# Merge stage: tile loads, norm and gating moved one tile further ahead of the output projection and layernorm

A Trainium2 kernel in raw Bass, reviewed for correctness before it was run.

## The reference

~~~python
import math
import jax, jax.numpy as jnp
from jax import lax
import numpy as np
D_MODEL = 1024
BATCH = 1
SEQ = 2048
DEPTH = 1
DEC_BATCH = 8
DEC_SEQ = 8
PAST_LEN = 2048
PAGE_SIZE = 128
N_META = 16
MIX_W = D_MODEL
GDN_DK = 128
GDN_DV = 128
GDN_HEADS = (MIX_W // 2) // GDN_DV
GDN_CHUNK = 64
CONV_W = 4
SB_HEAD_DIM = 64
SB_HEADS = (MIX_W // 2) // SB_HEAD_DIM
SB_BLOCK = 128
SB_BIAS_HI = -4.0
SB_BIAS_LO = -11.0
GDN_QK = GDN_HEADS * GDN_DK
GDN_VW = GDN_HEADS * GDN_DV
CONV_DIM = 2 * GDN_QK + GDN_VW
SB_W = SB_HEADS * SB_HEAD_DIM
PROJ_SIZES = (CONV_DIM, GDN_VW, GDN_HEADS, GDN_HEADS, SB_W, SB_W, SB_W, SB_W)
IN_DIM = CONV_DIM + GDN_VW + 2 * GDN_HEADS + 4 * SB_W
ALPHA = (2 * DEPTH) ** 0.25
BETA_INIT = (8 * DEPTH) ** -0.25
LN_EPS = 1e-5
RMS_EPS = 1e-6
L2_EPS = 1e-6
kernel_name = "hymba_gdn_stickbreak_step"
def _layernorm(x, g, b):
    xf = x.astype(jnp.float32)
    mu = jnp.mean(xf, -1, keepdims=True)
    var = jnp.mean(jnp.square(xf - mu), -1, keepdims=True)
    return (xf - mu) * lax.rsqrt(var + LN_EPS) * g.astype(jnp.float32) + b.astype(jnp.float32)
def _rmsnorm(x, g):
    return x * lax.rsqrt(jnp.mean(x * x, -1, keepdims=True) + RMS_EPS) * g.astype(jnp.float32)
def _l2norm(x):
    return x * lax.rsqrt(jnp.sum(x * x, -1, keepdims=True) + L2_EPS)
def _project(h, w_in):
    p = jnp.einsum('bld,de->ble', h, w_in).astype(jnp.float32)
    splits = [int(s) for s in np.cumsum(PROJ_SIZES)[:-1]]
    return jnp.split(p, splits, axis=-1)
def _causal_conv(x, buf, w):
    L = x.shape[1]
    xx = jnp.concatenate([buf, x], axis=1)
    wf = w.astype(jnp.float32)
    y = sum(xx[:, i:i + L] * wf[i] for i in range(CONV_W))
    return jax.nn.silu(y), xx[:, -(CONV_W - 1):]
def _gdn_qkv(c):
    B, L, _ = c.shape
    q, k, v = jnp.split(c, [GDN_QK, 2 * GDN_QK], axis=-1)
    q = _l2norm(q.reshape(B, L, GDN_HEADS, GDN_DK)) * (GDN_DK ** -0.5)
    k = _l2norm(k.reshape(B, L, GDN_HEADS, GDN_DK))
    v = v.reshape(B, L, GDN_HEADS, GDN_DV)
    return q, k, v
def _gdn_gates(a, b, a_log, dt_bias):
    g = -jnp.exp(a_log.astype(jnp.float32)) * jax.nn.softplus(a + dt_bias.astype(jnp.float32))
    return g, jax.nn.sigmoid(b)
def _gdn_chunked(q, k, v, g, beta, s0, chunk):
    B, L, H, DK = q.shape
    DV = v.shape[-1]
    n = L // chunk
    def blocks(t):
        return jnp.swapaxes(t.reshape((B, n, chunk) + t.shape[2:]), 2, 3)
    q, k, v, beta = blocks(q), blocks(k), blocks(v), blocks(beta)
    g = jnp.cumsum(blocks(g), axis=-1)
    idx = jnp.arange(chunk)
    causal = idx[:, None] >= idx[None, :]
    strict = idx[:, None] > idx[None, :]
    decay = jnp.exp(jnp.where(causal, g[..., :, None] - g[..., None, :], -jnp.inf))
    kb = k * beta[..., None]
    m = jnp.where(strict, jnp.einsum('bnhid,bnhjd->bnhij', kb, k) * decay, 0.0)
    rhs = jnp.concatenate([v * beta[..., None], kb * jnp.exp(g)[..., None]], axis=-1)
    sol = lax.linalg.triangular_solve(m + jnp.eye(chunk, dtype=m.dtype), rhs,
                                      left_side=True, lower=True, unit_diagonal=True)
    u, w = sol[..., :DV], sol[..., DV:]
    qk = jnp.einsum('bnhid,bnhjd->bnhij', q, k) * decay
    qd = q * jnp.exp(g)[..., None]
    gl = g[..., -1]
    kd = k * jnp.exp(gl[..., None] - g)[..., None]
    def step(s, xs):
        u_c, w_c, qk_c, qd_c, kd_c, gl_c = xs
        v_new = u_c - jnp.einsum('bhck,bhkv->bhcv', w_c, s)
        o = jnp.einsum('bhck,bhkv->bhcv', qd_c, s) + jnp.einsum('bhij,bhjv->bhiv', qk_c, v_new)
        s = s * jnp.exp(gl_c)[..., None, None] + jnp.einsum('bhck,bhcv->bhkv', kd_c, v_new)
        return s, o
    xs = tuple(jnp.moveaxis(t, 1, 0) for t in (u, w, qk, qd, kd, gl))
    s, o = lax.scan(step, s0, xs)
    return o.transpose(1, 0, 3, 2, 4).reshape(B, L, H, DV), s
def _sb_block(q, k, v, q_pos, k_pos, bias):
    z = jnp.einsum('bqhd,bkhd->bhqk', q.astype(jnp.float32), k.astype(jnp.float32)) * (SB_HEAD_DIM ** -0.5)
    z = z + bias.astype(jnp.float32)[None, :, None, None]
    vis = k_pos[None, :] < q_pos[:, None]
    log_keep = jnp.where(vis, jax.nn.log_sigmoid(-z), 0.0)
    after = lax.cumsum(log_keep, axis=3, reverse=True) - log_keep
    a = jnp.where(vis, jnp.exp(jax.nn.log_sigmoid(z) + after), 0.0)
    return jnp.einsum('bhqk,bkhd->bqhd', a, v.astype(jnp.float32))
def _merge(h, o_gdn, z_gdn, o_sb, z_sb, gdn_norm_g, w_out, ln_g, ln_b):
    B, L, _ = h.shape
    og = _rmsnorm(o_gdn, gdn_norm_g).reshape(B, L, GDN_VW) * jax.nn.silu(z_gdn)
    osb = o_sb.reshape(B, L, SB_W) * jax.nn.silu(z_sb)
    mix = jnp.einsum('ble,ed->bld', jnp.concatenate([og, osb], axis=-1), w_out.astype(jnp.float32))
    return _layernorm(ALPHA * h.astype(jnp.float32) + mix, ln_g, ln_b).astype(h.dtype)
def _prompt_layer(h, w_in, conv_w, a_log, dt_bias, gdn_norm_g, sb_bias, w_out, ln_g, ln_b):
    B, L, _ = h.shape
    c, zg, a, b, q, k, v, zs = _project(h, w_in)
    c, conv_buf = _causal_conv(c, jnp.zeros((B, CONV_W - 1, CONV_DIM), jnp.float32), conv_w)
    gq, gk, gv = _gdn_qkv(c)
    g, beta = _gdn_gates(a, b, a_log, dt_bias)
    m = N_META
    s0 = jnp.zeros((B, GDN_HEADS, GDN_DK, GDN_DV), jnp.float32)
    o_meta, s1 = _gdn_chunked(gq[:, :m], gk[:, :m], gv[:, :m], g[:, :m], beta[:, :m], s0, m)
    o_real, s2 = _gdn_chunked(gq[:, m:], gk[:, m:], gv[:, m:], g[:, m:], beta[:, m:], s1, GDN_CHUNK)
    o_gdn = jnp.concatenate([o_meta, o_real], axis=1)
    q = q.reshape(B, L, SB_HEADS, SB_HEAD_DIM)
    k = k.reshape(B, L, SB_HEADS, SB_HEAD_DIM)
    v = v.reshape(B, L, SB_HEADS, SB_HEAD_DIM)
    pos = jnp.arange(L, dtype=jnp.int32)
    o_sb_meta = _sb_block(q[:, :m], k[:, :m], v[:, :m], pos[:m], pos[:m], sb_bias)
    n_blk = (L - m) // SB_BLOCK
    qb = jnp.moveaxis(q[:, m:].reshape(B, n_blk, SB_BLOCK, SB_HEADS, SB_HEAD_DIM), 1, 0)
    pb = pos[m:].reshape(n_blk, SB_BLOCK)
    ob = lax.map(lambda t: _sb_block(t[0], k, v, t[1], pos, sb_bias), (qb, pb))
    o_sb_real = jnp.moveaxis(ob, 0, 1).reshape(B, L - m, SB_HEADS, SB_HEAD_DIM)
    o_sb = jnp.concatenate([o_sb_meta, o_sb_real], axis=1)
    y = _merge(h, o_gdn, zg, o_sb, zs, gdn_norm_g, w_out, ln_g, ln_b)
    return y, k.astype(h.dtype), v.astype(h.dtype), s2, conv_buf.astype(h.dtype)
def _sample_layer(h, cache_k, cache_v, page_table, state_gdn, state_conv,
                  w_in, conv_w, a_log, dt_bias, gdn_norm_g, sb_bias, w_out, ln_g, ln_b):
    B, T, _ = h.shape
    c, zg, a, b, q, k, v, zs = _project(h, w_in)
    c, conv_buf = _causal_conv(c, state_conv.astype(jnp.float32), conv_w)
    gq, gk, gv = _gdn_qkv(c)
    g, beta = _gdn_gates(a, b, a_log, dt_bias)
    o_gdn, s_new = _gdn_chunked(gq, gk, gv, g, beta, state_gdn.astype(jnp.float32), T)
    q = q.reshape(B, T, SB_HEADS, SB_HEAD_DIM)
    k = k.reshape(B, T, SB_HEADS, SB_HEAD_DIM)
    v = v.reshape(B, T, SB_HEADS, SB_HEAD_DIM)
    past = page_table.shape[1] * cache_k.shape[1]
    k_pos = jnp.arange(past + T, dtype=jnp.int32)
    q_pos = k_pos[past:]
    def one_seq(t):
        pt, q1, k1, v1 = t
        kk = jnp.concatenate([cache_k[pt].reshape(past, SB_HEADS, SB_HEAD_DIM).astype(jnp.float32), k1], axis=0)
        vv = jnp.concatenate([cache_v[pt].reshape(past, SB_HEADS, SB_HEAD_DIM).astype(jnp.float32), v1], axis=0)
        return _sb_block(q1[None], kk[None], vv[None], q_pos, k_pos, sb_bias)[0]
    o_sb = lax.map(one_seq, (page_table, q, k, v))
    y = _merge(h, o_gdn, zg, o_sb, zs, gdn_norm_g, w_out, ln_g, ln_b)
    return y, k.astype(h.dtype), v.astype(h.dtype), s_new, conv_buf.astype(h.dtype)
def setup_inputs(seed: int = 0) -> dict:
    key = jax.random.key(seed)
    ks = jax.random.split(key, 20)
    nrm = jax.random.normal
    n_pages = PAST_LEN // PAGE_SIZE
    n_phys = (DEC_BATCH * n_pages * 5) // 4
    x_prompt = nrm(ks[0], (BATCH, SEQ, D_MODEL), jnp.float32)
    x_sample = nrm(ks[1], (DEC_BATCH, DEC_SEQ, D_MODEL), jnp.float32)
    cache_k = nrm(ks[2], (DEPTH, n_phys, PAGE_SIZE, SB_HEADS, SB_HEAD_DIM), jnp.float32)
    cache_v = nrm(ks[3], (DEPTH, n_phys, PAGE_SIZE, SB_HEADS, SB_HEAD_DIM), jnp.float32)
    page_table = jax.random.permutation(ks[4], n_phys)[:DEC_BATCH * n_pages].reshape(DEC_BATCH, n_pages).astype(jnp.int32)
    state_gdn = 0.1 * nrm(ks[5], (DEPTH, DEC_BATCH, GDN_HEADS, GDN_DK, GDN_DV), jnp.float32)
    state_conv = nrm(ks[6], (DEPTH, DEC_BATCH, CONV_W - 1, CONV_DIM), jnp.float32)
    meta_tokens = nrm(ks[7], (N_META, D_MODEL), jnp.float32)
    ln_in_g = 1.0 + 0.02 * nrm(ks[8], (D_MODEL,), jnp.float32)
    ln_in_b = 0.02 * nrm(ks[9], (D_MODEL,), jnp.float32)
    w_in = nrm(ks[10], (DEPTH, D_MODEL, IN_DIM), jnp.float32) * (D_MODEL ** -0.5)
    conv_w = nrm(ks[11], (DEPTH, CONV_W, CONV_DIM), jnp.float32) * (CONV_W ** -0.5)
    a_log = jnp.log(jax.random.uniform(ks[12], (DEPTH, GDN_HEADS), jnp.float32, 1.0, 16.0))
    dt = jnp.exp(jax.random.uniform(ks[13], (DEPTH, GDN_HEADS), jnp.float32, math.log(1e-3), math.log(1e-1)))
    dt_bias = dt + jnp.log(-jnp.expm1(-dt))
    gdn_norm_g = 1.0 + 0.02 * nrm(ks[14], (DEPTH, GDN_DV), jnp.float32)
    sb_bias = jnp.broadcast_to(jnp.linspace(SB_BIAS_HI, SB_BIAS_LO, SB_HEADS, dtype=jnp.float32), (DEPTH, SB_HEADS)) \
        + 0.1 * nrm(ks[18], (DEPTH, SB_HEADS), jnp.float32)
    w_out = nrm(ks[15], (DEPTH, MIX_W, D_MODEL), jnp.float32) * (MIX_W ** -0.5) * BETA_INIT
    ln_out_g = 1.0 + 0.02 * nrm(ks[16], (DEPTH, D_MODEL), jnp.float32)
    ln_out_b = 0.02 * nrm(ks[17], (DEPTH, D_MODEL), jnp.float32)
    return {"x_prompt": x_prompt, "x_sample": x_sample, "cache_k": cache_k, "cache_v": cache_v,
            "page_table": page_table, "state_gdn": state_gdn, "state_conv": state_conv,
            "meta_tokens": meta_tokens, "ln_in_g": ln_in_g, "ln_in_b": ln_in_b, "w_in": w_in,
            "conv_w": conv_w, "a_log": a_log, "dt_bias": dt_bias, "gdn_norm_g": gdn_norm_g,
            "sb_bias": sb_bias, "w_out": w_out, "ln_out_g": ln_out_g, "ln_out_b": ln_out_b}
def reference(x_prompt, x_sample, cache_k, cache_v, page_table, state_gdn, state_conv,
              meta_tokens, ln_in_g, ln_in_b, w_in, conv_w, a_log, dt_bias, gdn_norm_g,
              sb_bias, w_out, ln_out_g, ln_out_b):
    B = x_prompt.shape[0]
    meta = jnp.broadcast_to(meta_tokens[None].astype(x_prompt.dtype), (B, N_META, D_MODEL))
    hp = _layernorm(jnp.concatenate([meta, x_prompt], axis=1), ln_in_g, ln_in_b).astype(x_prompt.dtype)
    hs = _layernorm(x_sample, ln_in_g, ln_in_b).astype(x_sample.dtype)
    kp, vp, ksm, vsm, sp, ss, cp, cs = [], [], [], [], [], [], [], []
    for l in range(DEPTH):
        hp, k1, v1, s1, c1 = _prompt_layer(hp, w_in[l], conv_w[l], a_log[l], dt_bias[l], gdn_norm_g[l],
                                           sb_bias[l], w_out[l], ln_out_g[l], ln_out_b[l])
        hs, k2, v2, s2, c2 = _sample_layer(hs, cache_k[l], cache_v[l], page_table, state_gdn[l], state_conv[l],
                                           w_in[l], conv_w[l], a_log[l], dt_bias[l], gdn_norm_g[l],
                                           sb_bias[l], w_out[l], ln_out_g[l], ln_out_b[l])
        kp.append(k1); vp.append(v1); sp.append(s1); cp.append(c1)
        ksm.append(k2); vsm.append(v2); ss.append(s2); cs.append(c2)
    y_prompt = hp[:, N_META:]
    y_sample = hs
    return (y_prompt, y_sample, jnp.stack(kp), jnp.stack(vp), jnp.stack(ksm), jnp.stack(vsm),
            jnp.stack(sp), jnp.stack(ss), jnp.stack(cp), jnp.stack(cs))
_drawn_inputs = setup_inputs
def setup_inputs(seed=0):
    import zlib
    import numpy as np
    out = dict(_drawn_inputs(seed))
    spreads = {}
    factors = {'cache_k': 4.8,
     'cache_v': 3.698,
     'gdn_norm_g': 8.0,
     'sb_bias': 3.453,
     'ln_out_g': 2.86,
     'ln_out_b': 2.874}
    for name, (base, spread) in spreads.items():
        noise = np.random.default_rng([zlib.crc32(name.encode()), seed]).standard_normal(out[name].shape)
        drawn = base * np.exp(spread * noise) if base else spread * noise
        out[name] = __import__('jax').numpy.asarray(drawn.astype(out[name].dtype))
    for name, factor in factors.items():
        out[name] = (out[name] * factor).astype(out[name].dtype)
    return out
~~~

## The kernel before

This version passed the check below.

Parts that the change does not touch are left out, as marked.

~~~python
from contextlib import ExitStack
import numpy as np
import concourse.bass as bass
from concourse import mybir
F32 = mybir.dt.float32
I32 = mybir.dt.int32
ALU = mybir.AluOpType
ACT = mybir.ActivationFunctionType
ds = bass.ds
P = 128
D = 1024
KC = D // P
SEQ, N_META = 2048, 16
SEQS, STEPS = 8, 8
NS = SEQS * STEPS
NT = 1 + SEQ // P
TOK = NT * P
M0 = P - N_META
GH, DK = 4, 128
SH, SD = 8, 64
PAIRS = SH // 2
HALF = 512
CONV = 4
CB = 12
PAGE, PAGES = 128, 16
COL_ZG, COL_AB, COL_Q, COL_K, COL_V, COL_ZS = 1536, 2048, 2056, 2568, 3080, 3592
IN_DIM = 4104
ALPHA = 2.0 ** 0.25
LN_EPS, RMS_EPS, L2_EPS = 1e-5, 1e-6, 1e-6
CHUNKS = [(0, 512), (512, 512), (1024, 512), (1536, 512), (2048, 128)]
START = 1
LEVELS = 7
C_ID, C_UT, C_ONE, C_LM, C_U8, C_MB = 0, P, 2 * P, 3 * P, (3 + LEVELS) * P, (3 + LEVELS) * P + NS
C_MH = C_MB + 112
C_NM = C_MH + 1
C_W = C_NM + P
# ... lines 37 to 48 left out
class Program:
    def __init__(self, nc, io, stack, debug):
# ... lines 51 to 53 left out
        def scratch(name, shape):
            return nc.dram_tensor(name, shape, F32, kind=kind).ap()
# ... lines 56 to 59 left out
        self.ps = stack.enter_context(nc.psum_tensor("ps", [P, 8, 512], F32))
# ... lines 61 to 73 left out
    def sb(self, name, shape, dt=F32, stack=None):
        return (stack or self.stack).enter_context(self.nc.sbuf_tensor(name, shape, dt))
    def sem(self, name):
        self.stage_sems.append(self.nc.alloc_semaphore(name=name))
# ... lines 78 to 89 left out
def setup(p):
    nc, io = p.nc, p.io
    loaded, turned, copied = p.sem("su_loaded"), p.sem("su_turned"), p.sem("su_copied")
    with ExitStack() as st:
# ... lines 94 to 112 left out
        def _(dve):
            dve.wait_ge(turned, START + 1)
            dve.tensor_copy(p.sc[:, :, :].rearrange("p c i -> p (c i)"), p.ps[:, 0, 0:28 * CB]).then_inc(copied, 1)
            dve.tensor_copy(p.lnT[:, :], p.ps[:, 1, 0:16]).then_inc(copied, 1)
            dve.tensor_scalar(p.small[:, 16:24], p.small[:, 8:16], -1.0, None, ALU.mult).then_inc(copied, 1)
            dve.wait_ge(copied, START + 3)
def token_major(p, hT):
# ... lines 120 to 134 left out
    with ExitStack() as st:
# ... lines 136 to 148 left out
        def _(sp):
            def load(t, b):
                sp.wait_ge(normed, START + t - 1)
                sp.dma_start(xin[:, b, :], io["x_prompt"][0, ds((t - 1) * P, P), :]).then_inc(x_loaded[b], 16)
            def store(t, b):
                sp.wait_ge(shifted, START + t + 1)
                sp.dma_start(p.h_rows[ds(t, 1)].rearrange("a p d -> (a p) d"), hg[:, :]).then_inc(h_stored, 16)
# ... lines 156 to 209 left out
        def _(dve):
            def norm(t, b, loaded):
# ... lines 212 to 219 left out
                dve.wait_ge(stats, START + 3 * t + 3)
                dve.tensor_scalar(mv[:, 2:3], mv[:, 1:2], LN_EPS, None, ALU.add).then_inc(centred, 1)
                dve.wait_ge(rooted, START + t + 1)
                if not (isinstance(t, int) and t == 0):
# ... lines 224 to 267 left out
        def _(act):
            def evacuate(t, b):
                act.wait_ge(turned, START + t + 1)
                first = isinstance(t, int) and t == 0
# ... lines 272 to 304 left out
def channel_major(p, hT):
# ... lines 306 to 313 left out
    with ExitStack() as st:
# ... lines 315 to 322 left out
        COLS = (0, 512, 1024)
        STEPS_N = 4 + 4
        @block.sync
        def _(sp):
            def load(h, k):
                sp.dma_start(wc[k][:, :, :], w[:, :, ds(h * P + COLS[k], P)]).then_inc(w_in[k], 16)
            def store(h, k):
                done = stored
                if k < 2:
# ... lines 332 to 349 left out
        def _(pe):
# ... lines 351 to 360 left out
            def sums(h, k):
                pe.wait_ge(squared, START + 2 * h + k + 1)
                for ci, (c0, n) in enumerate(CHUNKS):
                    pe.wait_ge(rooted, START + 10 * h + 5 * k + max(ci - 2, 0))
                    pe.matmul(ps[:, 5 + ci % 3, 0:n], p.ones, sq[:, c0:c0 + n], start=True, stop=True).then_inc(summed, 1)
            with pe.Fori(0, GH) as h:
                for k in range(3):
                    products(h, k)
# ... lines 369 to 371 left out
        def _(act):
            def evacuate(h, k):
                for ci, (c0, n) in enumerate(CHUNKS):
                    act.wait_ge(acc, START + 15 * h + 5 * k + ci + 1)
# ... lines 376 to 389 left out
            act.wait_ge(epsd, START + 2)
            with act.Fori(0, GH) as h:
                evacuate(h, 0)
                evacuate(h, 1)
                swish(h, 0)
                swish(h, 1)
                evacuate(h, 2)
                root(h, 0)
                root(h, 1)
                swish(h, 2)
        @block.vector
        def _(dve):
# ... lines 402 to 406 left out
            def convolve(h, k):
# ... lines 408 to 419 left out
                for i in range(CONV):
                    src, srcs = pre[k][:, M0 - 3 + i:TOK - 3 + i], xs[:, :, i:i + STEPS]
                    if i == 0:
                        dve.tensor_scalar(y[k][:, M0:TOK], src, wt[i], None, ALU.mult).then_inc(conv, 1)
                        dve.tensor_scalar(ys, srcs, wt[i], None, ALU.mult).then_inc(conv, 1)
                    else:
                        dve.wait_ge(conv, START + 8 * n + 2 * i)
# ... lines 427 to 430 left out
            def scale(h, k):
# ... lines 432 to 434 left out
                dve.tensor_tensor(y[k][:, :], y[k][:, :], nrm[:, :], ALU.mult).then_inc(scaled, 1)
            with dve.Fori(0, GH) as h:
                convolve(h, 0)
                convolve(h, 1)
# ... lines 439 to 442 left out
        def _(pool):
            pool.wait_ge(zeroed, START + 3)
            def square(h, k):
# ... lines 446 to 450 left out
                pool.tensor_tensor(sq[:, :], y[k][:, :], y[k][:, :], ALU.mult).then_inc(squared, 1)
            with pool.Fori(0, GH) as h:
                square(h, 0)
                square(h, 1)
def attention_heads(p, hT):
# ... lines 456 to 462 left out
    with ExitStack() as st:
# ... lines 464 to 468 left out
        def _(sp):
            def load(h, k):
                sp.dma_start(wc[k][:, :, :], w[:, :, ds(h * P + (COL_Q, COL_K)[k], P)]).then_inc(w_in[k], 16)
            def store(h):
                sp.wait_ge(evac, START + 10 * h + 10)
                sp.dma_start(p.chan[ds(h + 12, 1)].rearrange("a p n -> (a p) n"), y[0][:, :]).then_inc(stored, 16)
# ... lines 475 to 480 left out
            for k in range(2):
                load(0, k)
            with sp.Fori(0, PAIRS - 1) as h:
                for k in range(2):
                    sp.wait_ge(acc, START + 10 * h + 5 * (k + 1))
                    load(h + 1, k)
                store(h)
            store(PAIRS - 1)
            sp.wait_ge(stored, START + 16 * 8)
            sp.wait_ge(k_stored, START + 48 * 4)
        @block.tensor
        def _(pe):
            with pe.Fori(0, PAIRS) as h:
                for k in range(2):
                    pe.wait_ge(w_in[k], START + 16 * h + 16)
# ... lines 496 to 507 left out
        def _(act):
            with act.Fori(0, PAIRS) as h:
                for k in range(2):
                    for ci, (c0, n) in enumerate(CHUNKS):
# ... lines 512 to 517 left out
        def _(dve):
            with dve.Fori(0, PAIRS) as h:
                for g, n in groups:
                    dve.wait_ge(turned, START + 5 * h + g + 1)
# ... lines 522 to 524 left out
def delta_gates(p):
# ... lines 526 to 528 left out
    with ExitStack() as st:
# ... lines 530 to 535 left out
        def _(dve):
# ... lines 537 to 539 left out
            dve.wait_ge(d, START + 3)
            dve.tensor_scalar(ax[:, :, :], x[:, :, :], -1.0, None, ALU.mult).then_inc(d, 1)
            dve.wait_ge(d, START + 4)
            dve.tensor_tensor(ax[:, :, :], ax[:, :, :], x[:, :, :], ALU.max).then_inc(d, 1)
            dve.wait_ge(a, START + 4)
            dve.scalar_tensor_tensor(out=sp[:, :, :], in0=x[:, :, :], scalar=0.0, in1=sp[:, :, :], op0=ALU.max, op1=ALU.add).then_inc(d, 1)
            dve.tensor_scalar(eb[:, :, :], eb[:, :, :], 1.0, None, ALU.add).then_inc(d, 1)
            dve.wait_ge(d, START + 7)
            dve.scalar_tensor_tensor(out=p.g[:, :, :], in0=sp[:, :, :], scalar=-1.0, in1=ea[:, :].unsqueeze(1).broadcast_to(shape), op0=ALU.mult, op1=ALU.mult).then_inc(d, 1)
# ... lines 549 to 551 left out
            dve.wait_ge(d, START + 10)
            dve.tensor_scalar(p.g[:, 0, :], p.g[:, 0, :], before[:, 0:1], None, ALU.mult).then_inc(d, 1)
            dve.wait_ge(d, START + 11)
        @block.scalar
# ... lines 556 to 562 left out
def delta_net(p):
# ... lines 564 to 571 left out
    LV = 2 * (LEVELS - 1)
    G_BANK, K_BANK, Q_BANK, KS_BANK, VN_BANK, O_BANK = range(6)
    def heads(bank, h=None, n=P):
        v = ps[:, bank, :].rearrange("p (h n) -> p h n", h=GH)
        return v if h is None else v[:, h, :]
    with ExitStack() as st:
        def sb(name, shape=(P, GH, P)):
            return p.sb(name, list(shape), stack=st)
        ld = [sb(f"d_ld{b}", (P, 12, P)) for b in range(2)]
        kE, qE, QK, kd, vt, Ub = ([sb(f"d_{n}{b}") for b in range(2)] for n in ("kE", "qE", "QK", "kd", "vt", "Ub"))
        last = [sb(f"d_last{b}", (P, GH)) for b in range(2)]
        gB, dif, E1, E2, EG, A = (sb("d_" + n) for n in ("gB", "dif", "E1", "E2", "EG", "A"))
        ML = sb("d_ML", (P, LEVELS, GH, P))
        UT = [sb(f"d_UT{g}", (P, 2, 2, P)) for g in range(2)]
# ... lines 586 to 590 left out
        block = p.block(st)
        def once_per_turn(eng, t, what, value):
            if not isinstance(t, int) or value > 0:
                eng.wait_ge(s[what], START + value)
        @block.sync
        def _(sp):
            sp.wait_ge(s["zeroed_d"], START + 2)
            sp.dma_start(ld[0][:, :, M0:P], chan[:, :, M0:P]).then_inc(loaded[0], 16)
            sp.dma_start(ld[1][:, :, :], chan[:, :, P:2 * P]).then_inc(loaded[1], 16)
            def load(t, b):
                sp.wait_ge(s["kv_turned"], START + t - 1)
                sp.wait_ge(s["scaled_by_G"], START + t - 1)
                sp.dma_start(ld[b][:, :, :], chan[:, :, ds(t * P, P)]).then_inc(loaded[b], 16)
            def store(t):
                sp.wait_ge(s["o_ready"], START + t + 1)
                sp.dma_start(p.o_rows[ds(t, 1)].rearrange("a p n -> (a p) n")[:, 0:HALF],
                             ob[:, :, :].rearrange("p h n -> p (h n)")).then_inc(s["o_stored"], 16)
            with sp.Fori(0, (NT - 1) // 2 - 1) as i:
                load(2 * i + 2, 0)
                store(2 * i)
                load(2 * i + 3, 1)
                store(2 * i + 1)
            load(NT - 1, 0)
            for t in (NT - 3, NT - 2, NT - 1):
                store(t)
            sp.wait_ge(s["state"], START + NT + 1)
            sp.dma_start(p.io["gdn_prompt"][0, 0].rearrange("h k v -> k h v"), S[:, :, :]).then_inc(s["s_stored"], 16)
# ... lines 618 to 620 left out
        def _(pe):
            def begin(t, b, ld_count):
# ... lines 623 to 630 left out
                for h in range(GH):
                    m = pe.matmul(heads(K_BANK, h), ld[b][:, GH + h, :], ld[b][:, GH + h, :], start=True, stop=True)
                m.then_inc(s["kk_acc"], 1)
                pe.wait_ge(s["G_col"], START + t + 1)
                for h in range(GH):
                    m = pe.matmul(heads(Q_BANK, h), ld[b][:, GH + h, :], ld[b][:, h, :], start=True, stop=True)
                m.then_inc(s["qk_acc"], 1)
            def turn(t, b):
                pe.wait_ge(s["A_ready"], START + t + 1)
                pe.wait_ge(s["qk_ready"], START + t + 1)
                for h in range(GH):
                    pe.transpose(heads(K_BANK, h), ld[b][:, GH + h, :], p.ident)
                    m = pe.transpose(heads(Q_BANK, h), ld[b][:, 2 * GH + h, :], p.ident)
                m.then_inc(s["kv_turned"], 1)
            def turn_m0(t):
# ... lines 646 to 685 left out
            def outputs(t, b):
# ... lines 687 to 690 left out
                m.then_inc(s["o_acc"], 1)
            def prepare(t, b, ld_count, state=None):
                begin(t, b, ld_count)
                if state:
# ... lines 695 to 710 left out
            prepare(0, 0, 16)
            with pe.Fori(0, (NT - 1) // 2) as i:
                prepare(2 * i + 1, 1, 16 * i + 16, (2 * i, 0))
                prepare(2 * i + 2, 0, 16 * i + 32, (2 * i + 1, 1))
# ... lines 715 to 718 left out
        def _(dve):
# ... lines 720 to 726 left out
            def decays(t):
# ... lines 728 to 731 left out
                dve.wait_ge(s["G_diff"], START + t + 1)
                dve.tensor_scalar(E1[:, :, :], dif[:, :, :], 0.0, None, ALU.max).then_inc(s["G_clamped"], 1)
                once_per_turn(dve, t, "E2_masked", t)
                dve.tensor_scalar(E2[:, :, :], dif[:, :, :], 0.0, None, ALU.min).then_inc(s["G_clamped"], 1)
            def products(t, b):
                dve.wait_ge(s["decays"], START + t + 1)
# ... lines 738 to 774 left out
            def state_update(t, b):
# ... lines 776 to 779 left out
                m.then_inc(s["state"], 1)
            def prepare(t, b, state=None):
                spread(t)
                decays(t)
# ... lines 784 to 792 left out
            prepare(0, 0)
            with dve.Fori(0, (NT - 1) // 2) as i:
                prepare(2 * i + 1, 1, (2 * i, 0))
                prepare(2 * i + 2, 0, (2 * i + 1, 1))
# ... lines 797 to 799 left out
        def _(act):
# ... lines 801 to 819 left out
            def outputs(t):
                act.wait_ge(s["o_acc"], START + t + 1)
                act.wait_ge(s["o_stored"], START + 16 * t)
                act.activation(ob[:, :, :], heads(O_BANK), ACT.Copy).then_inc(s["o_ready"], 1)
            def prepare(t, b, state=None):
                decays(t, b)
                values(t, b)
                if state is not None:
                    state_vn(state)
                level(t, 1)
                if state is not None:
                    outputs(state)
                for l in range(2, LEVELS):
                    level(t, l)
            prepare(0, 0)
            with act.Fori(0, (NT - 1) // 2) as i:
                prepare(2 * i + 1, 1, 2 * i)
                prepare(2 * i + 2, 0, 2 * i + 1)
# ... lines 838 to 840 left out
        def _(pool):
            def prepare(t, b, ld_count):
# ... lines 843 to 845 left out
                for l in range(LEVELS):
                    mask = p.con[:, C_LM + l * P:C_LM + (l + 1) * P].unsqueeze(1).broadcast_to(bc)
                    pool.tensor_tensor(ML[:, l, :, :], A[:, :, :], mask, ALU.mult).then_inc(s["levels_masked"], 1)
                    if l == 2:
                        if not isinstance(t, int) or t >= 2:
                            pool.wait_ge(s["o_acc"], START + t - 1)
                        pool.wait_ge(loaded[b], START + ld_count)
                        pool.tensor_tensor(kE[b][:, :, :], ld[b][:, GH:2 * GH, :], EG[:, :, :], ALU.mult)
                        pool.tensor_tensor(qE[b][:, :, :], ld[b][:, 0:GH, :], EG[:, :, :], ALU.mult).then_inc(s["scaled_by_G"], 1)
            pool.memset(ld[0][:, :, 0:M0], 0.0).then_inc(s["zeroed_d"], 1)
            pool.wait_ge(s["zeroed_d"], START + 1)
            pool.memset(ob[:, :, :], 0.0).then_inc(s["zeroed_d"], 1)
            prepare(0, 0, 16)
            with pool.Fori(0, (NT - 1) // 2) as i:
                prepare(2 * i + 1, 1, 16 * i + 16)
                prepare(2 * i + 2, 0, 16 * i + 32)
# ... lines 862 to 883 left out
def sample_delta(p):
# ... lines 885 to 893 left out
    with ExitStack() as st:
        def sb(name, *shape):
            return p.sb("e_" + name, list(shape), stack=st)
        ld, S = sb("ld", P, 12, NS), sb("S", P, SEQS, GH, P)
        gB, Gc = sb("gB", NS, GH, P), sb("Gc", NS, GH)
        dif, E1, E2, A = (sb(n, NS, GH, NS) for n in ("dif", "E1", "E2", "A"))
# ... lines 900 to 912 left out
        def _(sp):
            sp.dma_start(ld[:, :, :], p.chan[0:12].rearrange("c p n -> p c n")[:, :, 0:NS]).then_inc(s["loaded"], 16)
            sp.dma_start(S[:, :, :, :].rearrange("p b h n -> p (b h) n"), p.io["state_gdn"][0].rearrange("b h k v -> k (b h) v")).then_inc(s["loaded"], 16)
            sp.wait_ge(s["o_ready"], START + 1)
# ... lines 917 to 921 left out
        def _(pe):
# ... lines 923 to 927 left out
            for h in range(GH):
                pe.matmul(b64(2)[:, h, :], ld[:, GH + h, :], ld[:, GH + h, :], start=True, stop=True)
                m = pe.matmul(b64(3)[:, h, :], ld[:, GH + h, :], ld[:, h, :], start=True, stop=True)
            m.then_inc(s["kk_acc"], 1)
            for h in range(GH):
                m = pe.transpose(b128(4)[:, h, :], ld[:, GH + h, :], p.ident)
            m.then_inc(s["k_turned"], 1)
            pe.wait_ge(s["masked"], START + 3)
# ... lines 936 to 984 left out
        def _(dve):
# ... lines 986 to 991 left out
            dve.wait_ge(s["dif"], START + 1)
            dve.tensor_scalar(E1[:, :, :], dif[:, :, :], 0.0, None, ALU.max).then_inc(s["clamped"], 1)
            dve.tensor_scalar(E2[:, :, :], dif[:, :, :], 0.0, None, ALU.min).then_inc(s["clamped"], 1)
            dve.wait_ge(s["decays"], START + 3)
            dve.wait_ge(s["kk_acc"], START + 1)
# ... lines 997 to 1009 left out
            dve.wait_ge(s["ks_acc"], START + 1)
            dve.tensor_tensor(rhsT[:, :, :], ld[:, 2 * GH:3 * GH, :], c64(6), ALU.subtract).then_inc(s["rhsT_ready"], 1)
            dve.wait_ge(s["UT_acc"], START + 1)
            dve.tensor_tensor(T[:, :, :], T[:, :, :], b64(3), ALU.subtract)
# ... lines 1014 to 1044 left out
        def _(pool):
            pool.wait_ge(s["decays"], START + 3)
            pool.tensor_tensor(E2[:, :, :], E2[:, :, :], u8.unsqueeze(1).broadcast_to(bc), ALU.mult).then_inc(s["E2_masked"], 1)
            pool.wait_ge(s["loaded"], START + 32)
            pool.tensor_tensor(kE[:, :, :], ld[:, GH:2 * GH, :], EG[:, :, :], ALU.mult).then_inc(s["scaled"], 1)
            pool.tensor_tensor(qE[:, :, :], ld[:, 0:GH, :], EG[:, :, :], ALU.mult).then_inc(s["scaled"], 1)
            pool.wait_ge(s["A_ready"], START + 1)
            for l in range(3):
                mask = p.con[0:NS, C_LM + l * P:C_LM + l * P + NS].unsqueeze(1).broadcast_to(bc)
                pool.tensor_tensor(ML[:, l, :, :], A[:, :, :], mask, ALU.mult).then_inc(s["masked"], 1)
ROWS = SEQ // P
LAG = 3
RING = 4
# ... lines 1058 to 1062 left out
def prompt_attention(p):
    nc, ps = p.nc, p.ps
    W = TOK
# ... lines 1066 to 1069 left out
    NPC, NG = first_piece[-1], first_group[-1]
# ... lines 1071 to 1076 left out
    with ExitStack() as st:
# ... lines 1078 to 1087 left out
        Z_BANK, T_BANK, O_BANK = 0, 4, 7
        L = N_META + SEQ
        SCAN_AT = 2
        AHEAD = 2
        def pair_columns(h):
            return ds(SD * h, P)
        def at_row(h, r):
            return (h, r) if r >= 0 else (h - 1, r + ROWS)
        def wait(eng, sem, n):
            if not isinstance(n, int) or n > 0:
                eng.wait_ge(sem, START + n)
        def over_heads(eng, step, flush):
            for r in range(ROWS):
                step(0, r)
            with eng.Fori(1, SH) as h:
                for r in range(ROWS):
                    step(h, r)
# ... lines 1105 to 1107 left out
        def _(sp):
            sp.wait_ge(filled, START + 1)
            sp.dma_start(v[M0:P, 0, 0:HALF], p.io["v_prompt"][0, 0, 0:N_META].rearrange("l h d -> l (h d)")).then_inc(v_loaded, 16)
            sp.dma_start(v[:, 1:, 0:HALF], p.io["v_prompt"][0, 0, N_META:].rearrange("(t p) h d -> p t (h d)", p=P)).then_inc(v_loaded, 16)
            def load(h, pair, half):
                wait(sp, z_acc, NPC * h)
                sp.dma_start(q[0:SD, :], p.chan[ds(pair + 12, 1), half * SD:half * SD + SD, P:TOK].rearrange("a p n -> (a p) n")).then_inc(qk_loaded, 16)
                sp.dma_start(k[0:SD, :], p.chan[ds(pair + 16, 1), half * SD:half * SD + SD, M0:TOK].rearrange("a p n -> (a p) n")).then_inc(qk_loaded, 16)
            def store(h):
                sp.wait_ge(o_copied, START + ROWS * (h + 1))
                sp.dma_start(p.o_rows[1:, :, ds(HALF + SD * h, SD)].rearrange("t p n -> p t n"), ob[:, :, :]).then_inc(o_stored, 16)
            load(0, 0, 0)
            load(1, 0, 1)
            store(0)
            with sp.Fori(1, PAIRS) as j:
                load(2 * j, j, 0)
                store(2 * j - 1)
                load(2 * j + 1, j, 1)
                store(2 * j)
            store(SH - 1)
            sp.wait_ge(o_stored, START + 16 * SH)
        @block.tensor
        def _(pe):
# ... lines 1131 to 1163 left out
            def values(h, r, g):
# ... lines 1165 to 1172 left out
                m.then_inc(av_done, 1)
            def second(h, r):
                for g in range(groups[r]):
                    n = first_group[r] + g
# ... lines 1177 to 1182 left out
            def step(h, r):
                scores(h, r)
                if not isinstance(h, int) or r >= LAG:
                    second(*at_row(h, r - LAG))
            pe.wait_ge(v_loaded, START + 32)
            over_heads(pe, step, second)
        @block.scalar
        def _(act):
            def gates(h, r):
                off = L - pieces[r][-1][1]
                for i, (c0, c1) in enumerate(pieces[r]):
# ... lines 1194 to 1202 left out
                    act.activation(a[r % RING][:, M0 + off + c0:M0 + off + c1], z, ACT.Sigmoid, scale=SD ** -0.5).then_inc(z_read, 1)
            over_heads(act, gates, lambda h, r: None)
        @block.vector
        def _(dve):
            def scan(h, r):
# ... lines 1208 to 1211 left out
                dve.tensor_tensor_scan(out[:, ::-1], src[:, ::-1], src[:, ::-1], 1.0, ALU.mult, ALU.bypass).then_inc(scanned, 1)
            def second(h, r, late):
                for g in range(groups[r]):
                    if g == min(SCAN_AT, groups[r] - 1):
# ... lines 1216 to 1225 left out
            def bias_row(h):
                wait(dve, z_acc, NPC * h)
                dve.tensor_scalar(k[SD:SD + 1, :], ones[SD:SD + 1, :], p.small[SD:SD + 1, ds(h + 8, 1)], None, ALU.mult).then_inc(ready, 1)
            def step(h, r):
                def late():
# ... lines 1231 to 1234 left out
                if not isinstance(h, int) or r >= LAG:
                    second(*at_row(h, r - LAG), late)
                else:
                    late()
            def flush(h, r):
                second(h, r, lambda: scan(h, ROWS - 1) if r == ROWS - LAG else None)
            dve.memset(v[:, 0, :], 0.0)
            dve.memset(v[:, 1:, HALF:HALF + SD], 0.0)
# ... lines 1243 to 1254 left out
        def _(pool):
            def step(h, r):
# ... lines 1257 to 1259 left out
                pool.tensor_tensor(w, w, x[r % 2][:, L - n + 1:L + 1], ALU.mult).then_inc(weighed, 1)
            over_heads(pool, step, lambda h, r: None)
def sample_attention(p):
    nc, ps = p.nc, p.ps
    GP = 4
    G = PAGES // GP
    PAST = PAGE * PAGES
    L = PAST + NS
    N_BANK, O_BANK, Z_BANK = 6, 7, 4
# ... lines 1269 to 1275 left out
    with ExitStack() as st:
# ... lines 1277 to 1291 left out
        def _(sp):
# ... lines 1293 to 1298 left out
            sp.wait_ge(table, START + 16)
            with sp.Fori(0, SEQS // 2) as it:
                for g in range(G):
                    for s in range(2):
                        n = 2 * g + s
                        with sp.Fori(0, GP) as j:
                            page = sp.value_load(pages[0:1, ds(2 * PAGES * it + PAGES * s + GP * g + j, 1)], min_val=0, max_val=p.n_phys - 1)
                            sp.wait_ge(av_done, START + 2 * it)
# ... lines 1307 to 1315 left out
        def _(pe):
            with pe.Fori(0, SEQS // 2) as it:
                def evacuated(n):
                    pe.wait_ge(kT_act, START + 2 * n)
# ... lines 1320 to 1370 left out
        def _(act):
# ... lines 1372 to 1374 left out
            def gates(it, g, c0, w):
# ... lines 1376 to 1381 left out
                act.activation(a[:, c0:c0 + w], z, ACT.Sigmoid, scale=SD ** -0.5, bias=bias[:, 0:1]).then_inc(gated, 1)
            with act.Fori(0, SEQS // 2) as it:
                for g in range(G):
                    for s in range(2):
# ... lines 1386 to 1404 left out
        def _(dve):
# ... lines 1406 to 1409 left out
            dve.wait_ge(once, START + 16 * (3 + 2 * SH))
            with dve.Fori(0, SEQS // 2) as it:
                dve.wait_ge(z_acc, START + 10 * it)
                for s in range(2):
# ... lines 1414 to 1444 left out
def merge(p):
    nc, io, ps = p.nc, p.io, p.ps
    loaded, g_once = [p.sem("m_even_loaded"), p.sem("m_odd_loaded")], p.sem("m_rows_loaded")
    rows_once = p.sem("m_out_rows_loaded")
    h_loaded = [p.sem("m_h_even_loaded"), p.sem("m_h_odd_loaded")]
    names = ("once", "zeroed", "squares", "mean_sq", "rms", "gated", "mixed", "turned", "mT_ready", "y_acc", "summed",
             "stats", "var", "rstd", "normed", "gained", "biased", "junked")
    s = {n: p.sem("m_" + n) for n in names}
    stored = [p.sem("y_even_stored"), p.sem("y_odd_stored")]
    with ExitStack() as st:
        def sb(name, *shape):
            return p.sb("m_" + name, list(shape), stack=st)
        w = sb("w", P, KC, D)
        gn, lng, lnb = sb("gn", P, DK), sb("lng", P, D), sb("lnb", P, D)
        o, gt, hh, mix, yb = ([sb(f"{n}{b}", P, D) for b in range(2)] for n in ("o", "gt", "hh", "mix", "yb"))
        mT = [sb(f"mT{b}", P, KC, P) for b in range(2)]
        junk, ss, rs = sb("junk", P, GH, DK), sb("ss", P, 4), sb("rs", P, 4)
        st6, mv = sb("st6", P, 2, 6), sb("mv", P, 4)
        block = p.block(st)
        def after(eng, sem, n):
            if not isinstance(n, int) or n > 0:
                eng.wait_ge(sem, START + n)
        @block.sync
        def _(sp):
            def load(t, b):
                if not isinstance(t, int) or t >= 2:
                    sp.wait_ge(s["mixed"], START + t - 1)
                for dst, src in ((o[b], p.o_rows), (gt[b], p.gates)):
                    sp.dma_start(dst[:, :], src[ds(t, 1)].rearrange("a p d -> (a p) d")).then_inc(loaded[b], 16)
            def load_h(t, b):
                if not isinstance(t, int) or t >= 2:
                    sp.wait_ge(s["summed"], START + t - 1)
                sp.dma_start(hh[b][:, :], p.h_rows[ds(t, 1)].rearrange("a p d -> (a p) d")).then_inc(h_loaded[b], 16)
            def store(t, b):
                sp.wait_ge(s["biased"], START + t + 1)
                sp.dma_start(io["y_prompt"][0, ds((t - 1) * P, P), :], yb[b][:, :]).then_inc(stored[b], 16)
            sp.wait_ge(s["zeroed"], START + 1)
            sp.dma_start(o[0][0:NS, :], p.o_rows[0][0:NS, :]).then_inc(loaded[0], 16)
            sp.dma_start(gt[0][:, :], p.gates[0]).then_inc(loaded[0], 16)
            sp.dma_start(gn[:, :], row(io["gdn_norm_g"][0])).then_inc(g_once, 16)
            load(1, 1)
            sp.dma_start(w[:, 0:KC // 2, :], io["w_out"][0].rearrange("(c p) n -> p c n", p=P)[:, 0:KC // 2, :]).then_inc(s["once"], 16)
            sp.dma_start(w[:, KC // 2:KC, :], io["w_out"][0].rearrange("(c p) n -> p c n", p=P)[:, KC // 2:KC, :]).then_inc(s["once"], 16)
            load_h(0, 0)
            sp.dma_start(lng[:, :], row(io["ln_out_g"][0])).then_inc(rows_once, 16)
            sp.dma_start(lnb[:, :], row(io["ln_out_b"][0])).then_inc(rows_once, 16)
            load(2, 0)
            load_h(1, 1)
            sp.wait_ge(s["biased"], START + 1)
            sp.dma_start(io["y_sample"].rearrange("b t d -> (b t) d"), yb[0][0:NS, :]).then_inc(stored[0], 16)
            with sp.Fori(0, (NT - 1) // 2 - 1) as i:
                load(2 * i + 3, 1)
                load_h(2 * i + 2, 0)
                store(2 * i + 1, 1)
                load(2 * i + 4, 0)
                load_h(2 * i + 3, 1)
                store(2 * i + 2, 0)
            load_h(NT - 1, 0)
            store(NT - 2, 1)
            store(NT - 1, 0)
            sp.wait_ge(stored[0], START + 16 * (NT // 2 + 1))
            sp.wait_ge(stored[1], START + 16 * (NT // 2))
        @block.tensor
        def _(pe):
            def turn(t, b):
                pe.wait_ge(s["mixed"], START + t + 1)
                after(pe, s["mT_ready"], t)
                for c in range(KC):
                    m = pe.transpose(ps[:, c // 4, (c % 4) * P:(c % 4 + 1) * P], mix[b][:, c * P:(c + 1) * P], p.ident)
                m.then_inc(s["turned"], 1)
            def products(t, b):
                pe.wait_ge(s["mT_ready"], START + t + 1)
                if not isinstance(t, int) or t >= 2:
                    pe.wait_ge(s["summed"], START + t)
                for f in range(2):
                    for c in range(KC):
                        m = pe.matmul(ps[:, 2 + 2 * b + f, :], mT[b][:, c, :], w[:, c, 512 * f:512 * f + 512], start=(c == 0), stop=(c == KC - 1))
                m.then_inc(s["y_acc"], 1)
            turn(0, 0)
            pe.wait_ge(s["once"], START + 32)
            with pe.Fori(0, (NT - 1) // 2) as i:
                turn(2 * i + 1, 1)
                products(2 * i, 0)
                turn(2 * i + 2, 0)
                products(2 * i + 1, 1)
            products(NT - 1, 0)
        def pipelined(eng, first, second):
            first(0, 0, 32)
            with eng.Fori(0, (NT - 1) // 2) as i:
                first(2 * i + 1, 1, 32 * i + 32)
                second(2 * i, 0, 16 * i)
                first(2 * i + 2, 0, 32 * i + 64)
                second(2 * i + 1, 1, 16 * i)
            second(NT - 1, 0, 16 * (NT // 2))
        @block.scalar
        def _(act):
            def first(t, b, ld):
                act.wait_ge(loaded[b], START + ld)
                after(act, s["rms"], t)
                for h in range(GH):
                    m = act.activation(junk[:, h, :], o[b][:, h * DK:(h + 1) * DK], ACT.Square, accum_out=ss[:, h:h + 1])
                m.then_inc(s["squares"], 1)
                act.wait_ge(s["turned"], START + t + 1)
                if not isinstance(t, int) or t >= 2:
                    act.wait_ge(s["y_acc"], START + t - 1)
                for f in range(2):
                    m = act.activation(mT[b][:, 4 * f:4 * f + 4, :].rearrange("p c n -> p (c n)"), ps[:, f, :], ACT.Copy)
                m.then_inc(s["mT_ready"], 1)
            pipelined(act, first, lambda t, b, n: None)
        @block.vector
        def _(dve):
            def first(t, b, ld):
                dve.wait_ge(s["squares"], START + t + 1)
                dve.tensor_scalar(rs[:, :], ss[:, :], 1.0 / DK, RMS_EPS, ALU.mult, ALU.add).then_inc(s["mean_sq"], 1)
                dve.wait_ge(s["rms"], START + t + 1)
                dve.wait_ge(s["gated"], START + t + 1)
                if not isinstance(t, int) or t >= 2:
                    dve.wait_ge(s["turned"], START + t - 1)
                for h in range(GH):
                    c = slice(h * DK, (h + 1) * DK)
                    dve.scalar_tensor_tensor(out=mix[b][:, c], in0=o[b][:, c], scalar=rs[:, h:h + 1], in1=gt[b][:, c], op0=ALU.mult, op1=ALU.mult)
                dve.tensor_tensor(mix[b][:, HALF:D], o[b][:, HALF:D], gt[b][:, HALF:D], ALU.mult).then_inc(s["mixed"], 1)
            def second(t, b, before):
                dve.wait_ge(s["y_acc"], START + t + 1)
                if not isinstance(t, int) or t >= 2:
                    dve.wait_ge(stored[b], START + before)
                dve.wait_ge(h_loaded[b], START + before + 16)
                for f in range(2):
                    c = slice(512 * f, 512 * f + 512)
                    dve.scalar_tensor_tensor(out=yb[b][:, c], in0=hh[b][:, c], scalar=ALPHA, in1=ps[:, 2 + 2 * b + f, :], op0=ALU.mult, op1=ALU.add).then_inc(s["junked"], 1)
                dve.wait_ge(s["junked"], START + 2 * t + 2)
                dve.tensor_copy(mv[:, 3:4], yb[b][:, 0:1]).then_inc(s["summed"], 1)
                dve.bn_stats(st6[:, 0, :], yb[b][:, 0:512]).then_inc(s["stats"], 1)
                dve.bn_stats(st6[:, 1, :], yb[b][:, 512:1024]).then_inc(s["stats"], 1)
                dve.wait_ge(s["stats"], START + 3 * t + 2)
                dve.tensor_copy(mv[:, 2:3], st6[:, 1, 0:1])
                dve.bn_aggr(mv[:, 0:2], st6[:, :, :].rearrange("p a b -> p (a b)")).then_inc(s["stats"], 1)
                dve.wait_ge(s["stats"], START + 3 * t + 3)
                dve.tensor_scalar(mv[:, 2:3], mv[:, 1:2], LN_EPS, None, ALU.add).then_inc(s["var"], 1)
                dve.wait_ge(s["rstd"], START + t + 1)
                dve.tensor_scalar(yb[b][:, :], yb[b][:, :], mv[:, 0:1], mv[:, 3:4], ALU.subtract, ALU.mult).then_inc(s["normed"], 1)
            pipelined(dve, first, second)
        @block.gpsimd
        def _(pool):
            pool.memset(o[0][NS:P, :], 0.0).then_inc(s["zeroed"], 1)
            pool.wait_ge(g_once, START + 16)
            def first(t, b, ld):
                pool.wait_ge(s["mean_sq"], START + t + 1)
                pool.tensor_tensor(rs[:, :], rs[:, :], p.con[:, C_MH:C_MH + 1].broadcast_to([P, 4]), ALU.pow).then_inc(s["rms"], 1)
                pool.wait_ge(loaded[b], START + ld)
                v = gt[b][:, 0:HALF].rearrange("p (h n) -> p h n", h=GH)
                pool.tensor_tensor(v, v, gn[:, :].unsqueeze(1).broadcast_to([P, GH, DK]), ALU.mult).then_inc(s["gated"], 1)
            def second(t, b, before):
                pool.wait_ge(s["var"], START + t + 1)
                pool.tensor_tensor(mv[:, 3:4], mv[:, 2:3], p.con[:, C_MH:C_MH + 1], ALU.pow).then_inc(s["rstd"], 1)
# ... lines 1600 to 1603 left out
                pool.tensor_tensor(yb[b][:, :], yb[b][:, :], lnb[:, :], ALU.add).then_inc(s["biased"], 1)
            pipelined(pool, first, second)
def build(nc, io, debug=False, stages=99):
    with ExitStack() as stack:
# ... lines 1608 to 1621 left out
_INS = ["x_prompt", "x_sample", "cache_k", "cache_v", "page_table", "state_gdn", "state_conv", "meta_tokens",
        "ln_in_g", "ln_in_b", "w_in", "conv_w", "a_log", "dt_bias", "gdn_norm_g", "sb_bias", "w_out", "ln_out_g", "ln_out_b"]
_OUTS = [("y_prompt", (1, SEQ, D)), ("y_sample", (SEQS, STEPS, D)),
# ... lines 1625 to 1628 left out
def kernel(**inputs):
# ... lines 1630 to 1638 left out
    for name, a in arrays.items():
        io[name] = nc.dram_tensor(name, a.shape, _mybir.dt.from_np(a.dtype), kind="ExternalInput").ap()
    for name, shape in _OUTS:
        io[name] = nc.dram_tensor(name, shape, F32, kind="ExternalOutput").ap()
# ... lines 1643 to 1646 left out
~~~

## The change

The merge stage gates each token tile, multiplies it by `w_out`, adds the scaled residual and normalises it. The change lets the front half (squares, RMS factor, gating) run two tiles ahead of the back half instead of one. ScalarE's work is split into `squares` and `evacuate`, so the next tile's statistics no longer wait for the current tile's transposes. The sync queue issues `load` and `load_h` earlier to feed the deeper pipeline, with prologues and tails peeled to match.

~~~diff
--- before.py
+++ after.py
@@ -1487,20 +1487,26 @@
             sp.dma_start(w[:, KC // 2:KC, :], io["w_out"][0].rearrange("(c p) n -> p c n", p=P)[:, KC // 2:KC, :]).then_inc(s["once"], 16)
             load_h(0, 0)
             sp.dma_start(lng[:, :], row(io["ln_out_g"][0])).then_inc(rows_once, 16)
             sp.dma_start(lnb[:, :], row(io["ln_out_b"][0])).then_inc(rows_once, 16)
+            load_h(1, 1)
             load(2, 0)
-            load_h(1, 1)
+            load(3, 1)
+            load(4, 0)
+            load_h(2, 0)
             sp.wait_ge(s["biased"], START + 1)
             sp.dma_start(io["y_sample"].rearrange("b t d -> (b t) d"), yb[0][0:NS, :]).then_inc(stored[0], 16)
-            with sp.Fori(0, (NT - 1) // 2 - 1) as i:
-                load(2 * i + 3, 1)
-                load_h(2 * i + 2, 0)
+            with sp.Fori(0, (NT - 5) // 2) as i:
+                load(2 * i + 5, 1)
+                load_h(2 * i + 3, 1)
                 store(2 * i + 1, 1)
-                load(2 * i + 4, 0)
-                load_h(2 * i + 3, 1)
+                load(2 * i + 6, 0)
+                load_h(2 * i + 4, 0)
                 store(2 * i + 2, 0)
+            load_h(NT - 2, 1)
+            store(NT - 4, 1)
             load_h(NT - 1, 0)
+            store(NT - 3, 0)
             store(NT - 2, 1)
             store(NT - 1, 0)
             sp.wait_ge(stored[0], START + 16 * (NT // 2 + 1))
             sp.wait_ge(stored[1], START + 16 * (NT // 2))
@@ -1529,29 +1535,44 @@
                 products(2 * i + 1, 1)
             products(NT - 1, 0)
         def pipelined(eng, first, second):
             first(0, 0, 32)
-            with eng.Fori(0, (NT - 1) // 2) as i:
-                first(2 * i + 1, 1, 32 * i + 32)
+            first(1, 1, 32)
+            with eng.Fori(0, (NT - 3) // 2) as i:
+                first(2 * i + 2, 0, 32 * i + 64)
                 second(2 * i, 0, 16 * i)
-                first(2 * i + 2, 0, 32 * i + 64)
+                first(2 * i + 3, 1, 32 * i + 64)
                 second(2 * i + 1, 1, 16 * i)
-            second(NT - 1, 0, 16 * (NT // 2))
+            first(NT - 1, 0, 16 * (NT + 1))
+            second(NT - 3, 0, 8 * (NT - 3))
+            second(NT - 2, 1, 8 * (NT - 3))
+            second(NT - 1, 0, 8 * (NT - 1))
         @block.scalar
         def _(act):
-            def first(t, b, ld):
+            def squares(t, b, ld):
                 act.wait_ge(loaded[b], START + ld)
                 after(act, s["rms"], t)
                 for h in range(GH):
                     m = act.activation(junk[:, h, :], o[b][:, h * DK:(h + 1) * DK], ACT.Square, accum_out=ss[:, h:h + 1])
                 m.then_inc(s["squares"], 1)
+            def evacuate(t, b):
                 act.wait_ge(s["turned"], START + t + 1)
                 if not isinstance(t, int) or t >= 2:
                     act.wait_ge(s["y_acc"], START + t - 1)
                 for f in range(2):
                     m = act.activation(mT[b][:, 4 * f:4 * f + 4, :].rearrange("p c n -> p (c n)"), ps[:, f, :], ACT.Copy)
                 m.then_inc(s["mT_ready"], 1)
-            pipelined(act, first, lambda t, b, n: None)
+            squares(0, 0, 32)
+            squares(1, 1, 32)
+            evacuate(0, 0)
+            with act.Fori(0, (NT - 3) // 2) as i:
+                squares(2 * i + 2, 0, 32 * i + 64)
+                evacuate(2 * i + 1, 1)
+                squares(2 * i + 3, 1, 32 * i + 64)
+                evacuate(2 * i + 2, 0)
+            squares(NT - 1, 0, 16 * (NT + 1))
+            evacuate(NT - 2, 1)
+            evacuate(NT - 1, 0)
         @block.vector
         def _(dve):
             def first(t, b, ld):
                 dve.wait_ge(s["squares"], START + t + 1)
~~~

## The check

The check is the build for the chip, then a run in the instruction-level simulator with its race detector on. The run must end, and the outputs must be finite and agree with the reference within bounds. The ways it can end:

A. it passes
B. a data race: two accesses to the same memory (SBUF, PSUM or DRAM) that nothing orders, a PSUM bank conflict among them
C. a semaphore race: a wait that different increments can meet, or an increment or clear that is not ordered with a wait and can change what the wait sees
D. deadlock or hang: instructions wait on each other for ever, whether the build finds the cycle, the simulator stops, or the run times out
E. NaN or inf turns up in an output or on the way
F. wrong values: finite, but they differ from the reference by more than the check allows
G. a read of memory that was never written or still holds another tile's data, or an access out of bounds
H. the build refuses the kernel: no space, an operand or instruction that the hardware rules do not allow, or a check of the builder such as low-precision accumulation
I. the chip stops the program with an error

## The review, before the run

Here NT = 17, so the tiles are 0 to 16.

**Coverage**
- Sync loads 0–4 in the prologue, then `2*i+5` and `2*i+6` over 6 trips, giving 5–16.
- `load_h` covers 0–2, then 3–14, then 15 and 16.
- Stores cover the sample rows, 1–12 in the loop, then 13, 14, 15, 16.
- `pipelined` runs `first` on 0, 1, 2–15, 16 and `second` on 0–13, 14, 15, 16. ScalarE's two halves each cover 0–16. Nothing is skipped or repeated.

**DMA counts**
- `first(2*i+3, 1, 32*i+64)`: at i=0, tiles 1 and 3 give 64. Tile 16 is the ninth even tile, 288 = `16 * (NT + 1)`.
- `second(14)` waits `stored[0]` 112: the sample store plus 2–12 is seven stores. `second(15)` waits `stored[1]` 112: 1–13 is seven. `second(16)` waits 128 stored and 144 in `h_loaded[0]`, nine loads.
- The closing waits of 144 and 128 match nine and eight stores.
- Each new load on a parity semaphore is issued only after that parity's previous tile was consumed, so partial increments cannot mix.

**Buffer reuse**
- `o`, `gt`: `load(t)` waits `mixed` ≥ t−1, so `first(t-2)` is done. That step had itself waited on `squares` and `gated`.
- `hh`: `load_h(t)` waits `summed` ≥ t−1, raised after the `junked` wait.
- `mix`: `first(t)` waits `turned` ≥ t−1. Tiles 0 and 1 are fresh.
- `ss`, `junk`: `squares(t)` keeps `after(act, s["rms"], t)`. `rms` follows `mean_sq`, which follows the previous squares.
- `mT`: `evacuate(t)` waits `y_acc` ≥ t−1. Banks 0–1: `turn(t)` waits `mT_ready` ≥ t.
- Banks 2–5: products wait `summed` ≥ t, which is stricter than needed.
- `yb`: `second(t)` waits for the same-parity store.
- `mv`, `st6`: `second` stays in ascending order, so `3 * t` and `2 * t` still count correctly. In the tail, three `second` calls run back to back; `junked`, `stats` and `rstd` separate their uses.

**Deadlock**
- Start: `load(4,0)` needs `first(2)`, which needs `squares(2)`. That follows `evacuate(0)`, which needs `turn(0)` and only `first(0)`.
- `load_h(2,0)` needs `second(0)`, which needs `products(0)`, then `turn(1)`, then `first(1)`. All inputs are already issued.
- Steady state: `products(t)` needs `second(t-1)`, which follows `first(t+1)`. PE's own `turn(t+1)` already needs that.
- In sync trip i, `load(2*i+5)` needs `first(2*i+3)`, whose data was issued one trip earlier (or in the prologue). `load_h(2*i+3)` needs `second(2*i+1)`, whose residual was issued just as early.
- Tail: `load_h(16)` needs `second(14)`, after `first(16)`. `load(16)` was issued in the last trip.

**Least trusted place: the single `rs`**
Before, `squares(t)` followed the evacuation of t−1. The wait on `squares` therefore proved that the `rs` reads of `first(t-1)` had finished. Now `squares(1)` needs only `rms` ≥ 1.

VectorE's `tensor_scalar(rs[:, :], ss[:, :], ...)` in `first(1)` is thus behind the `scalar=rs[:, h:h + 1]` reads of `first(0)` by program order alone. The same holds from `first(1)` to `first(2)`. From there a `second` with its `junked` self-wait stands between.

This is write-after-read on one in-order engine. The stale case that the Trainium skill ("VectorE: DVE Perf Modes") measures is read-after-write. Pool's in-place `pow` waits for the new `mean_sq`, which completes after the old reads. It should hold unless the detector demands a semaphore even here.

**Numerics, space and bounds**
No arithmetic or tile shape changes. The largest index is 2·5+6 = 16, in range. Every buffer is still written before it is read.

Chances: A 67%, B 19%, C 4%, D 5%, E 1%, F 2%, G 1%, H 1%, I 0%.

Forecast: A

## The result

The version failed with a data race.

~~~text
RaceCondition: Single-core race (core 0)
WRITE(m_rs) without proper synchronization with prior op READ(m_rs) which is DVE instruction #1752, but this WRITE is only synchronized with DVE instructions through #1751.
Prior Instruction I-7940 : DVE TensorScalarPtr wait:S[m_gated]>=2 out=[dt.float32@m_mix0_set:[[1024, 128], [1, 128]]] in=[dt.float32@m_o0_set:[[1024, 128], [1, 128]], dt.float32@m_rs_set:[[4, 128], [1, 1]], dt.float32@m_gt0_set:[[1024, 128], [1, 128]]] op0=AluOpType.mult reverse0=False op1=AluOpType.mult reverse1=False apply_transpose=False is_tensor_scalar_addr=False is_scalar_tensor_tensor=True is_tensor_tensor_scan=False negate_second_output=False 
Current Instruction I-7946 : DVE TensorScalarPtr wait:S[m_squares]>=3 out=[dt.float32@m_rs_set:[[4, 128], [1, 4]]] in=[dt.float32@m_ss_set:[[4, 128], [1, 4]], 0.0078125, 0.000001] op0=AluOpType.mult reverse0=False op1=AluOpType.add reverse1=False apply_transpose=False is_tensor_scalar_addr=False is_scalar_tensor_tensor=False is_tensor_tensor_scan=False negate_second_output=False  update:S[m_mean_sq]++1
~~~

## The repair

A later version passed the same check. Against the failing version:

~~~diff
--- before.py
+++ after.py
@@ -1570,18 +1570,19 @@
                 squares(2 * i + 3, 1, 32 * i + 64)
                 evacuate(2 * i + 2, 0)
             squares(NT - 1, 0, 16 * (NT + 1))
             evacuate(NT - 2, 1)
             evacuate(NT - 1, 0)
         @block.vector
         def _(dve):
             def first(t, b, ld):
                 dve.wait_ge(s["squares"], START + t + 1)
+                after(dve, s["mixed"], t)
                 dve.tensor_scalar(rs[:, :], ss[:, :], 1.0 / DK, RMS_EPS, ALU.mult, ALU.add).then_inc(s["mean_sq"], 1)
                 dve.wait_ge(s["rms"], START + t + 1)
                 dve.wait_ge(s["gated"], START + t + 1)
                 if not isinstance(t, int) or t >= 2:
                     dve.wait_ge(s["turned"], START + t - 1)
                 for h in range(GH):
                     c = slice(h * DK, (h + 1) * DK)
                     dve.scalar_tensor_tensor(out=mix[b][:, c], in0=o[b][:, c], scalar=rs[:, h:h + 1], in1=gt[b][:, c], op0=ALU.mult, op1=ALU.mult)
                 dve.tensor_tensor(mix[b][:, HALF:D], o[b][:, HALF:D], gt[b][:, HALF:D], ALU.mult).then_inc(s["mixed"], 1)
~~~

## Why

**The fault.** `rs` is a single buffer of four columns. In `first(t)` on VectorE it is written by `dve.tensor_scalar(rs[:, :], ss[:, :], 1.0 / DK, RMS_EPS, ALU.mult, ALU.add)`. Pool raises it to a power in place, and four `scalar_tensor_tensor` calls then read it through `scalar=rs[:, h:h + 1]`. The change lost the edge that orders the reads of tile 0 before the write of tile 1.

**Reading the message.** START is 1.
- The current instruction carries `wait:S[m_squares]>=3`. From `START + t + 1` this gives t = 1, the `rs` write of `first(1)`.
- The prior instruction carries `wait:S[m_gated]>=2`, which gives t = 0, and it writes `m_mix0`. It is one of the four reads in `first(0)`. The wait sits on it, so it is most likely the h = 0 call.

**Why the order stops at #1751.** ScalarE now runs `squares(0, 0, 32)`, `squares(1, 1, 32)`, `evacuate(0, 0)`.
- `squares(1)` waits `after(act, s["rms"], t)`, that is `rms` ≥ 2.
- Pool raises that after waiting `mean_sq` ≥ 2, which the `rs` write of `first(0)` raised.
- So `squares` ≥ 3 proves that the `rs` write of tile 0 is complete, and nothing later on VectorE.

That write is, by inference, #1751, and the read is #1752. The waits `first(0)` itself made, on `rms` and `gated`, lead back to Pool and add nothing.

**Why the earlier version passed.** ScalarE's old `first(0)` ended with the evacuation, which waits `turned` for tile 0. PE's `turn(0)` waits `s["mixed"]`, raised by the last VectorE instruction of `first(0)`, after all four reads. The old `first(1)` computed its squares after that, so `squares` ≥ 3 carried the edge.

On VectorE, `first(0)` and `first(1)` were already adjacent before the change. For the reported pair the cause is therefore the split on ScalarE, not the new VectorE order.

A second pair is exposed by both edits together: `first(1)` to `first(2)`.
- `squares(2)` follows `evacuate(0)` but no later evacuation, and its `loaded` and `rms` waits do not reach the reads of `first(1)`, so it proves `mixed` for tile 0 but not tile 1.
- `second(0)`, which used to stand between them with its `junked` self-wait, now comes after `first(2)`.

The tool stopped at the first pair, so this second one was not shown by a run. From `first(3)` on, a `second` and its `junked` wait lie between.

**The repair.** One line is added: `after(dve, s["mixed"], t)` before the `rs` write.
- At t = 0 it emits nothing.
- At t = 1 it waits `mixed` ≥ 2, which the last instruction of `first(0)` raises.
- In the loop it waits `START + t`, the count of all earlier tiles.

It cannot deadlock, because every increment comes from an instruction earlier on the same queue. It restores a real ordering edge and hides no access from the detector. It also covers the second pair.

**Lines not involved.** The repaired version keeps the sync queue's new `load` and `load_h` order, the peeled tails, the `pipelined` rewrite and the ScalarE split unchanged, and it passes. They need no other correction for this check.

**Not settled.** The runs do not show whether the outputs of the failing version were right. A second `rs` buffer might also remove the fault (not run). What the added wait costs in time was not shown.

## On a chip

Nothing shown settles it. The Trainium skill's page "VectorE: DVE Perf Modes" measures stale data for a read after a write on the same engine with no semaphore between, and removes it with one intervening VectorE op. Here the hazard is a write after a read, and in the code the `mix` `tensor_tensor` stands between the last `rs` read and the next `rs` write, so harm on a chip looks unlikely but is unmeasured.

## The review in hindsight

The review named the cause exactly and chose another letter. It saw that `squares(1)` "needs only `rms` ≥ 1", that the write in `first(1)` is behind the reads of `first(0)` "by program order alone", and that the same holds for `first(1)` to `first(2)`.

The step that went wrong is the conclusion "It should hold unless the detector demands a semaphore even here." The premise, "This is write-after-read on one in-order engine", is true. The forecast, with B at 19%, took it as likelier than not that the detector accepts program order on one engine as order. No line shown supports that. The page it leaned on measures stale reads after writes and nowhere declares a write after a read safe. Outcome B turns on what the race detector accepts, not on what the silicon would do.

The review's own working pointed the other way. It relied on the `junked` self-wait, a wait by VectorE on a VectorE increment, to clear the later tiles. It also stated that the old order had "proved" the reads finished through a semaphore chain. A chain that existed in the passing version and is gone in the new one was a reason to put B above A.

The rest of its tracing agrees with the evidence: the repaired version leaves those parts unchanged and passes.

## What to carry to other kernels

When work is moved earlier on one engine, list every ordering that other engines got for free from the old position, here `mixed` → `turned` → `squares`. For each single-buffered tile, check that its next write still waits on something raised after its last read. Here the detector did not accept program order on VectorE as order for a write after a read; a wait on the engine's own later increment satisfied it.
